# Reordered stage schedule for cross-attention and routing, with earlier softmax scaling and deferred last-group gate differences

A Trainium2 kernel in raw Bass, reviewed for correctness before it was run.

## The reference

~~~python
import jax, jax.numpy as jnp
from jax import lax
import numpy as np
D_MODEL = 1024
BATCH = 1
SEQ = 512
DEPTH = 1
DEC_BATCH = 1
DEC_SEQ = 1024
PAST_LEN = 128
N_MEM = 256
GRID_W = 64
HEAD_DIM = 64
D_MIX = D_MODEL
D_SGU = D_MIX // 2
SGU_HEADS = D_SGU // HEAD_DIM
D_NA = D_MIX - D_SGU
NA_HEADS = D_NA // HEAD_DIM
D_IN = 2 * D_SGU + 3 * D_NA
CHUNK = 128
NA_KH_MAX = 8
NA_KW = 16
NA_QCOLS = 16
NA_KCOLS = 2 * NA_KW
N_COL_BLOCKS = GRID_W // NA_QCOLS
XA_HEADS = 4
XA_HEAD_DIM = 128
D_XA = XA_HEADS * XA_HEAD_DIM
N_GROUPS = 4
EXPERTS_PER_GROUP = 8
N_EXPERTS = N_GROUPS * EXPERTS_PER_GROUP
TOP_K_IN_GROUP = 2
D_EXPERT = 128
EPS = 1e-6
kernel_name = 'hymba_gmlp_natten_hmoe_encoder'
def rmsnorm(x, g):
    xf = x.astype(jnp.float32)
    y = xf * lax.rsqrt(jnp.mean(xf * xf, axis=-1, keepdims=True) + EPS)
    return (y * g.astype(jnp.float32)).astype(x.dtype)
def _na_col_tables():
    c0 = np.arange(N_COL_BLOCKS) * NA_QCOLS
    cs = np.clip(c0 - NA_KW // 2, 0, GRID_W - NA_KCOLS)
    qcol = c0[:, None] + np.arange(NA_QCOLS)[None, :]
    kcol = cs[:, None] + np.arange(NA_KCOLS)[None, :]
    wstart = np.clip(qcol - NA_KW // 2, 0, GRID_W - NA_KW)
    kc = kcol[:, None, :]
    inwin = (kc >= wstart[..., None]) & (kc < wstart[..., None] + NA_KW)
    rel = kc - qcol[:, :, None]
    rel_idx = np.clip(rel, -(NA_KW - 1), NA_KW - 1) + NA_KW - 1
    return kcol, inwin, rel_idx
def spatial_gating(a, w_s, b_s, g_v):
    bsz, t = a.shape[:2]
    u, v = jnp.split(a, 2, axis=-1)
    v = rmsnorm(v, g_v).reshape(bsz, t // CHUNK, CHUNK, SGU_HEADS, HEAD_DIM)
    mixed = jnp.einsum('hpq,bcqhd->bcphd', w_s, v) + b_s.T[None, None, :, :, None]
    return u * mixed.reshape(bsz, t, D_SGU)
def neighbourhood_attention(q, k, v, rpb):
    bsz, t = q.shape[:2]
    rows = t // GRID_W
    kh = min(NA_KH_MAX, rows)
    qg = q.reshape(bsz, rows, GRID_W, NA_HEADS, HEAD_DIM)
    kg = k.reshape(bsz, rows, GRID_W, NA_HEADS, HEAD_DIM)
    vg = v.reshape(bsz, rows, GRID_W, NA_HEADS, HEAD_DIM)
    kcol, inwin, rel_col = _na_col_tables()
    col_bias = rpb[:, :, rel_col]
    mask = jnp.asarray(inwin)[None, None, :, :, None, :]
    scale = HEAD_DIM ** -0.5
    def row_block(r):
        rs = jnp.clip(r - kh // 2, 0, rows - kh)
        qr = lax.dynamic_index_in_dim(qg, r, axis=1, keepdims=False)
        qr = qr.reshape(bsz, N_COL_BLOCKS, NA_QCOLS, NA_HEADS, HEAD_DIM)
        kr = lax.dynamic_slice_in_dim(kg, rs, kh, axis=1)[:, :, kcol]
        vr = lax.dynamic_slice_in_dim(vg, rs, kh, axis=1)[:, :, kcol]
        s = jnp.einsum('bnqhd,brnchd->bhnqrc', qr, kr).astype(jnp.float32) * scale
        row_off = rs + jnp.arange(kh) - r + NA_KH_MAX - 1
        bias = jnp.take(col_bias, row_off, axis=1).transpose(0, 2, 3, 1, 4)
        s = jnp.where(mask, s + bias.astype(jnp.float32), -jnp.inf)
        p = jax.nn.softmax(s.reshape(s.shape[:4] + (-1,)), axis=-1).reshape(s.shape).astype(vr.dtype)
        o = jnp.einsum('bhnqrc,brnchd->bnqhd', p, vr)
        return o.reshape(bsz, GRID_W, D_NA)
    out = lax.map(row_block, jnp.arange(rows))
    return out.transpose(1, 0, 2, 3).reshape(bsz, t, D_NA)
def parallel_mixer(hn, w_in, g_sgu_v, sgu_w, sgu_b, na_rpb, g_out_a, g_out_b, w_out):
    bsz, t, _ = hn.shape
    proj = hn @ w_in
    a = jax.nn.gelu(proj[..., :2 * D_SGU])
    y_a = spatial_gating(a, sgu_w, sgu_b, g_sgu_v)
    q, k, v = jnp.split(proj[..., 2 * D_SGU:], 3, axis=-1)
    shp = (bsz, t, NA_HEADS, HEAD_DIM)
    y_b = neighbourhood_attention(q.reshape(shp), k.reshape(shp), v.reshape(shp), na_rpb)
    y = jnp.concatenate([rmsnorm(y_a, g_out_a), rmsnorm(y_b, g_out_b)], axis=-1)
    return y @ w_out
def memory_cross_attention(hn, memn, w_q, w_kv, w_o):
    bsz, t, _ = hn.shape
    q = (hn @ w_q).reshape(bsz, t, XA_HEADS, XA_HEAD_DIM)
    k, v = jnp.split(memn @ w_kv, 2, axis=-1)
    k = k.reshape(bsz, N_MEM, XA_HEADS, XA_HEAD_DIM)
    v = v.reshape(bsz, N_MEM, XA_HEADS, XA_HEAD_DIM)
    s = jnp.einsum('bthd,bmhd->bhtm', q, k).astype(jnp.float32) * (XA_HEAD_DIM ** -0.5)
    p = jax.nn.softmax(s, axis=-1).astype(v.dtype)
    o = jnp.einsum('bhtm,bmhd->bthd', p, v).reshape(bsz, t, D_XA)
    return o @ w_o
def hierarchical_moe(hn, w_rg, w_re, w_gate, w_up, w_down):
    bsz, t, d = hn.shape
    xf = hn.reshape(-1, d)
    g_prob = jax.nn.softmax((xf @ w_rg).astype(jnp.float32), axis=-1)
    g_top, g_idx = lax.top_k(g_prob, 1)
    e_logits = (xf @ w_re).astype(jnp.float32).reshape(-1, N_GROUPS, EXPERTS_PER_GROUP)
    e_sel = jnp.take_along_axis(e_logits, g_idx[:, :, None], axis=1)[:, 0]
    e_top, e_idx = lax.top_k(jax.nn.softmax(e_sel, axis=-1), TOP_K_IN_GROUP)
    e_top = e_top / jnp.sum(e_top, axis=-1, keepdims=True)
    weights = g_top * e_top
    expert_id = g_idx * EXPERTS_PER_GROUP + e_idx
    gates = jnp.sum(jax.nn.one_hot(expert_id, N_EXPERTS, dtype=jnp.float32) * weights[..., None], axis=1)
    hg = jnp.einsum('nd,edf->nef', xf, w_gate)
    hu = jnp.einsum('nd,edf->nef', xf, w_up)
    act = jax.nn.silu(hg) * hu * gates[..., None].astype(hn.dtype)
    out = jnp.einsum('nef,efd->nd', act, w_down)
    return out.reshape(bsz, t, d)
def encoder_trunk(x, mem, g_mix, w_in, g_sgu_v, sgu_w, sgu_b, na_rpb, g_out_a, g_out_b, w_out,
                  g_xattn, g_mem, w_xq, w_xkv, w_xo, g_moe, w_router_group, w_router_expert,
                  w_exp_gate, w_exp_up, w_exp_down, g_final):
    h = x
    for l in range(DEPTH):
        h = h + parallel_mixer(rmsnorm(h, g_mix[l]), w_in[l], g_sgu_v[l], sgu_w[l], sgu_b[l],
                               na_rpb[l], g_out_a[l], g_out_b[l], w_out[l])
        h = h + memory_cross_attention(rmsnorm(h, g_xattn[l]), rmsnorm(mem, g_mem[l]),
                                       w_xq[l], w_xkv[l], w_xo[l])
        h = h + hierarchical_moe(rmsnorm(h, g_moe[l]), w_router_group[l], w_router_expert[l],
                                 w_exp_gate[l], w_exp_up[l], w_exp_down[l])
    return rmsnorm(h, g_final)
def setup_inputs(seed: int = 0) -> dict:
    key = jax.random.key(seed)
    ks = jax.random.split(key, 32)
    nrm = lambda k, shape, s: jax.random.normal(k, shape, jnp.float32) * s
    gain = lambda k, shape: 1.0 + 0.02 * jax.random.normal(k, shape, jnp.float32)
    L = DEPTH
    return {
        'x_prompt': nrm(ks[0], (BATCH, SEQ, D_MODEL), 1.0),
        'x_sample': nrm(ks[1], (DEC_BATCH, DEC_SEQ, D_MODEL), 1.0),
        'mem_prompt': nrm(ks[2], (BATCH, N_MEM, D_MODEL), 1.0),
        'mem_sample': nrm(ks[3], (DEC_BATCH, N_MEM, D_MODEL), 1.0),
        'g_mix': gain(ks[4], (L, D_MODEL)),
        'w_in': nrm(ks[5], (L, D_MODEL, D_IN), D_MODEL ** -0.5),
        'g_sgu_v': gain(ks[6], (L, D_SGU)),
        'sgu_w': nrm(ks[7], (L, SGU_HEADS, CHUNK, CHUNK), CHUNK ** -0.5),
        'sgu_b': 1.0 + nrm(ks[8], (L, SGU_HEADS, CHUNK), 0.02),
        'na_rpb': nrm(ks[9], (L, NA_HEADS, 2 * NA_KH_MAX - 1, 2 * NA_KW - 1), 0.1),
        'g_out_a': gain(ks[10], (L, D_SGU)),
        'g_out_b': gain(ks[11], (L, D_NA)),
        'w_out': nrm(ks[12], (L, D_MIX, D_MODEL), D_MIX ** -0.5),
        'g_xattn': gain(ks[13], (L, D_MODEL)),
        'g_mem': gain(ks[14], (L, D_MODEL)),
        'w_xq': nrm(ks[15], (L, D_MODEL, D_XA), D_MODEL ** -0.5),
        'w_xkv': nrm(ks[16], (L, D_MODEL, 2 * D_XA), D_MODEL ** -0.5),
        'w_xo': nrm(ks[17], (L, D_XA, D_MODEL), D_XA ** -0.5),
        'g_moe': gain(ks[18], (L, D_MODEL)),
        'w_router_group': nrm(ks[19], (L, D_MODEL, N_GROUPS), D_MODEL ** -0.5),
        'w_router_expert': nrm(ks[20], (L, D_MODEL, N_EXPERTS), D_MODEL ** -0.5),
        'w_exp_gate': nrm(ks[21], (L, N_EXPERTS, D_MODEL, D_EXPERT), D_MODEL ** -0.5),
        'w_exp_up': nrm(ks[22], (L, N_EXPERTS, D_MODEL, D_EXPERT), D_MODEL ** -0.5),
        'w_exp_down': nrm(ks[23], (L, N_EXPERTS, D_EXPERT, D_MODEL), D_EXPERT ** -0.5),
        'g_final': gain(ks[24], (D_MODEL,)),
    }
def reference(x_prompt, x_sample, mem_prompt, mem_sample, g_mix, w_in, g_sgu_v, sgu_w, sgu_b, na_rpb,
              g_out_a, g_out_b, w_out, g_xattn, g_mem, w_xq, w_xkv, w_xo, g_moe, w_router_group,
              w_router_expert, w_exp_gate, w_exp_up, w_exp_down, g_final):
    y_prompt = encoder_trunk(x_prompt, mem_prompt, g_mix, w_in, g_sgu_v, sgu_w, sgu_b, na_rpb, g_out_a,
                             g_out_b, w_out, g_xattn, g_mem, w_xq, w_xkv, w_xo, g_moe, w_router_group,
                             w_router_expert, w_exp_gate, w_exp_up, w_exp_down, g_final)
    y_sample = encoder_trunk(x_sample, mem_sample, g_mix, w_in, g_sgu_v, sgu_w, sgu_b, na_rpb, g_out_a,
                             g_out_b, w_out, g_xattn, g_mem, w_xq, w_xkv, w_xo, g_moe, w_router_group,
                             w_router_expert, w_exp_gate, w_exp_up, w_exp_down, g_final)
    return (y_prompt, y_sample)
_drawn_inputs = setup_inputs
def setup_inputs(seed=0):
    import zlib
    import numpy as np
    out = dict(_drawn_inputs(seed))
    spreads = {}
    factors = {'g_sgu_v': 3.302,
     'sgu_b': 3.382,
     'g_out_a': 2.897,
     'g_out_b': 2.825,
     'g_xattn': 8.0,
     'g_mem': 5.429,
     'g_final': 8.114,
     'g_moe': 8.0}
    for name, (base, spread) in spreads.items():
        noise = np.random.default_rng([zlib.crc32(name.encode()), seed]).standard_normal(out[name].shape)
        drawn = base * np.exp(spread * noise) if base else spread * noise
        out[name] = __import__('jax').numpy.asarray(drawn.astype(out[name].dtype))
    for name, factor in factors.items():
        out[name] = (out[name] * factor).astype(out[name].dtype)
    return out
~~~

## The kernel before

This version passed the check below.

Parts that the change does not touch are left out, as marked.

~~~python
import concourse.bass as bass
from concourse import mybir
from contextlib import ExitStack
F32 = mybir.dt.float32
F32R = mybir.dt.float32r
I32 = mybir.dt.int32
ALU = mybir.AluOpType
ACT = mybir.ActivationFunctionType
AX = mybir.AxisListType.X
P = 128
D = 1024
KT = D // P
SEQ_P, SEQ_S = 512, 1024
T = SEQ_P + SEQ_S
NT = T // P
CH = 512
NCH = T // CH
N_MEM = 256
HALF = 512
NH = 8
HD = 64
NPAIR = NH // 2
GW = 64
KC = 32
QC = 16
QROWS = 4
GTOK = QROWS * GW
NKG = T // GTOK
KREL = 12
XH = 4
NG, EPG = 4, 8
NE = NG * EPG
FE = 128
EPS = 1e-6
MASKED = -1.0e30
NA_SCALE = HD ** -0.5
XA_SCALE = P ** -0.5
NA_GROUPS = [((0, 1), 4, False), ((0, 1), 0, False),
             ((2, 3), 4, False), ((2, 3, 4), 0, True), ((3, 4, 5), 0, True), ((4, 5), 0, False)]
COL_START = [0, 8, 24, 32]
NOVER = (2 * T + NE * (P - 1)) // P - NE
NOVER += 4 - NOVER % 4
NBLK = NE + NOVER
TG = 4
RING = 6
W_RING = 10
OVER_SLOTS = (2, 6, 8, 9, 0, 1)
AHEAD = 6
EARLY = 4
N_EARLY = 2 * EARLY * P
FAR = 2 * T
FINAL_ORDER = (0, 4, 5, 1, 6, 2, 8, 3, 10, 7, 11, 9)
BY_PE = (1, 2, 3, 7, 9)
BY_DVE = tuple(t for t in FINAL_ORDER if t not in BY_PE)
def hymba_encoder(nc, a, y_prompt, y_sample):
    ctx = ExitStack()
    with ctx:
        def sem(name):
            return ctx.enter_context(nc.semaphore(name))
# ... lines 60 to 66 left out
        bank = [ctx.enter_context(nc.psum_tensor(f"bank{i}", [P, 512], F32)) for i in range(8)]
        def dram(name, shape, dt=F32):
            return nc.dram_tensor(name, shape, dt, kind="Internal").ap()
# ... lines 70 to 118 left out
        H = at(0, NT, D)
# ... lines 120 to 144 left out
        H_T_KB = [(64, 184), (80, 88)]
# ... lines 146 to 184 left out
        iota_j = at(193.625, NT - 1)
        first_g = at(193.6875, NG)
        first_e = at(193.75, EPG)
        token = at(193.8125, 2, 2 * NT)[:, :, 0:NT]
# ... lines 189 to 209 left out
        SUM_BANKS = ((4, 7), (0, 1), (2, 3))
# ... lines 211 to 224 left out
        MADE_CONST, MADE_BIAS, MADE_LAST_BIAS, MADE_ROUTE = 4, 8, 9, 22
# ... lines 226 to 247 left out
        sx_done, sx_max, sx_neg, px_exp, sx_rcp, px_ready, ptx_done, ptx_evac = (
            sem(n) for n in ("sx_done", "sx_max", "sx_neg", "px_exp", "sx_rcp", "px_ready", "ptx_done", "ptx_evac"))
        route, route_exp, exp_done, chosen, count_done, slot_ready = (
            sem(n) for n in ("route", "route_exp", "exp_done", "chosen", "count_done", "slot_ready"))
        slots_done, table_ready = (
            sem(n) for n in ("slots_done", "table_ready"))
# ... lines 254 to 275 left out
                eng.wait_ge(patch_here[t % 4], patch_count(t))
        def yg_count(t):
            return (16 + 16 * NT // 2 if t % AHEAD < 2 else 0) + 32 * (t // AHEAD + 1)
        TPC = CH // P
        norms = [("mem", n) for n in range(4)] + [("h", t) for t in range(NT)] + [("moe", t) for t in range(NT)]
        groups = []
        stages = []
        def mm(*group):
            stages.append(("mm", len(groups)))
            groups.append(group)
        def T_of(*norm):
            stages.append(("T", norms.index(norm)))
        def interleave(*lists):
            longest = max(len(calls) for calls in lists)
            for n in range(longest):
                for calls in lists:
                    for m in range(n * len(calls) // longest, (n + 1) * len(calls) // longest):
                        calls[m][0](*calls[m][1:])
        def routing_of(tiles):
            calls = [(T_of, "moe", tiles[0])]
            for t, nxt in zip(tiles, tiles[1:]):
                calls += [(mm, "route", t), (T_of, "moe", nxt)]
            return calls + [(mm, "route", tiles[-1])]
        def S(n):
            stages.append(("S", n))
        def PT(n):
            stages.append(("PT", n))
        def xo_of(c):
            return [(mm, "xo", TPC * c + t, half) for t in range(TPC) for half in range(2)]
        interleave([(mm, "k_mem", h, seq) for seq in range(2) for h in range(XH)], [(T_of, "h", n) for n in range(3)])
        interleave([(mm, "v_mem", n) for n in range(4)], [(T_of, "h", 3)])
        interleave([(T_of, "h", TPC + n) for n in range(TPC)], [(mm, "q", 0, h) for h in range(XH)])
        interleave([(T_of, "h", 2 * TPC + n) for n in range(TPC)], [(mm, "q", 1, h) for h in range(XH)], [(S, n) for n in range(4)])
        for c in range(NCH):
            softmax = [] if c == 0 else [(S, 8 * c + n) for n in range(4)]
            for n in range(8):
                softmax.append((PT, 8 * c + n))
                if n < 4:
                    softmax.append((S, 8 * c + 4 + n))
            if c == 0:
                interleave(softmax, [(mm, "q", 2, h) for h in range(XH)])
            elif c + 1 < NCH:
                interleave(softmax, xo_of(c - 1))
            else:
                interleave(softmax, xo_of(c - 1), routing_of(range(TPC)))
            for h in range(XH):
                mm("o", c, h)
        def out_group(t, half):
            mm("xo", t, half)
        def route_group(t):
            mm("route", t)
        def route_T(t):
            T_of("moe", t)
        def count_stage(g):
            stages.append(("count", g))
        def slots_stage(g):
            stages.append(("slots", g))
        out_group(8, 0), route_T(4), out_group(8, 1), route_T(5), route_group(4)
        out_group(9, 0), route_T(6), route_group(5), out_group(9, 1), route_T(7), route_group(6)
        count_stage(0)
        out_group(10, 0), route_group(7), out_group(10, 1), route_T(8)
        out_group(11, 0), slots_stage(0), out_group(11, 1)
        route_T(9), route_group(8), route_T(10), route_group(9), route_T(11)
        count_stage(1)
        route_group(10), route_group(11)
        slots_stage(1)
        count_stage(2)
        slots_stage(2)
        place = {st: n for n, st in enumerate(stages)}
        sq_at, pre_at = {4: 0, 5: 0}, {4: 0}
        for n in range(6, 4 + NT):
            sq_at[n] = place["T", n - 2] + 1
        for n in range(4 + NT, len(norms)):
            sq_at[n] = place["T", max(n - 4, 3 + NT)] + 1
        for n in range(5, len(norms)):
            pre_at[n] = place["T", n - 1 if n < 4 + NT else max(n - 3, 3 + NT)]
        for n, (kind, t) in enumerate(norms):
            if kind == "moe":
                after = place["mm", groups.index(("xo", t, 1))] + 1
                sq_at[n] = max(sq_at[n], after)
                pre_at[n] = max(pre_at[n], min(after + 1, place["T", n]))
            if kind != "mem":
                sq_at[n], pre_at[n] = max(sq_at[n], sq_at.get(n - 1, 0)), max(pre_at[n], pre_at.get(n - 1, 0))
        before_group = {("k_mem", 1, 1): [("w_xv", 0), ("w_xv", 1)], ("k_mem", 2, 1): [("w_xv", 2), ("w_xv", 3)],
                        ("v_mem", 3): [("w_xq", 0), ("w_xq", 1)], ("q", 0, 0): [("w_xq", 2), ("w_xq", 3)]}
        choose_after = {("mm", "xo", 8, 0): (0, 0), ("mm", "xo", 8, 1): (0, 1), ("mm", "xo", 9, 0): (0, 2), ("mm", "route", 5): (0, 3),
                        ("mm", "route", 7): (1, 0), ("mm", "xo", 10, 1): (1, 1), ("mm", "xo", 11, 1): (1, 2), ("mm", "route", 8): (1, 3)}
        before_group.update({("o", 0, h): [("w_xo", h)] for h in range(XH)})
        order = []
        scaled = 0
        for k, st in enumerate(stages):
            ready = [("pre", n) for n in range(4, len(norms)) if pre_at[n] == k]
            order += [("sq", n) for n in range(4, len(norms)) if sq_at[n] == k]
            if st[0] == "T" and norms[st[1]][0] == "h":
                t = norms[st[1]][1]
                if pre_at[st[1]] == k:
                    order += ready[:1]
                    ready = ready[1:]
                halves = [("h", t, half) for half in range(2)]
                order += [st] + [("hi", key) for key in halves] + ready + [("lo", key) for key in halves]
                continue
            order += ready
            if st[0] == "mm":
                for key in before_group.get(groups[st[1]], []):
                    order += [("hi", key), ("lo", key)]
            if st[0] == "PT":
                order += [("px", n) for n in range(scaled, st[1] + 1)]
                scaled = max(scaled, st[1] + 1)
            if st == ("count", 2):
                order += [("choose", (2, part)) for part in range(4)]
            order.append(st)
            if st[0] == "mm" and ("mm", *groups[st[1]]) in choose_after:
                order.append(("choose", choose_after["mm", *groups[st[1]]]))
            if st[0] == "S" and st[1] - 1 >= scaled:
                order += [("px", n) for n in range(scaled, st[1])]
                scaled = st[1]
        n_groups = {g: n for n, g in enumerate(groups)}
        n_norms = {g: n for n, g in enumerate(norms)}
        def norm_bank(n):
            kind, t = norms[n]
            return 6 if kind == "mem" else 2 if kind == "moe" and t >= TPC and t % 2 == 1 else 0
        def norm_rows(n):
            kind, t = norms[n]
            return hs[t % 4] if kind == "moe" else hs[n % 2]
        def norm_col(n):
            kind, t = norms[n]
            return 8 + n if kind == "mem" else 12 + t % 4 if kind == "moe" else 4 + n % 2
        def group_bank(n):
            return bank[2 + n] if n < 2 else bank[4 + n % 2]
        def overflow_blocks(eng, body):
            used = eng.value_load(over_n[0:1, 0:1], min_val=0, max_val=NOVER)
            with eng.Fori(0, NOVER // RING) as i:
                with ExitStack() as nested:
                    for n in range(RING):
                        nested.enter_context(eng.If(used > RING * i + n))
                        body(NE + RING * i + n, n % 2, n, i, NE // 2 + RING // 2 * i + n // 2)
        def over_weights(n, i):
            slot = OVER_SLOTS[n]
# ... lines 414 to 416 left out
        NSTEP = 2 * NKG
        def is_first(i, j):
            return isinstance(i, int) and i == 0 and j == 0
        HI_W_IN = {(1, 0): 0, (1, 1): 2, (0, 0): 3, (0, 1): 4, (2, 0): 5, (2, 1): 6}
        LO_W_IN = {**HI_W_IN, (1, 0): 1}
# ... lines 422 to 426 left out
        N_STEPS = NPAIR * NSTEP
        W_OUT_STEPS = {16: (0, 0), 18: (0, 1), 20: (0, 2), 22: (0, 3), 24: (0, 4), 26: (0, 5), 28: (0, 6), 30: (0, 7),
                       32: (1, 0), 33: (1, 1), 34: (1, 2), 36: (1, 3), 38: (1, 4), 39: (1, 5), 41: (1, 6), 42: (1, 7)}
        def val_rows(part, n, r):
            groups = slice(2 * part, 2 * part + 2)
            src = v_att[2 * part * GTOK:2 * (part + 1) * GTOK].rearrange("(g r c) d -> r c g d", r=QROWS, c=GW)
            dst = vals.rearrange("p (g n) d -> p n g d", n=4)[r * KC:(r + 1) * KC, n, groups]
# ... lines 434 to 439 left out
        in_projection = [("w_xk", 0), ("w_xk", 1), ("mem", 0), ("mem", 1), ("mem", 2), ("mem", 3), ("w_xk", 2), ("w_xk", 3)]
        for key in in_projection + [st[1] for st in order if st[0] == "lo"]:
            lo_at[key] = split_y(NT - 1) + 1 + len(lo_at)
        for key in in_projection + [st[1] if st[0] == "hi" else groups[st[1]] for st in order
                                    if st[0] == "hi" or st[0] == "mm" and groups[st[1]][0] == "o"]:
            hi_at[key] = split_y(NT - 1) + 1 + len(hi_at)
        def split_expert_at(e, h):
            return split_y(NT - 1) + 1 + len(hi_at) + 2 * e + h
        def attention_split(key):
            kind, *which = key
            if kind == "mem":
                seq, m = which[0] // 2, slice(which[0] % 2 * P, (which[0] % 2 + 1) * P)
                return mem_hi[seq][:, :, m], mem_T[seq][:, :, m], mem_lo[seq][:, :, m]
            if kind == "h":
                t, half = which
                buf, cols = t // TPC % 2, slice(t % TPC * P, (t % TPC + 1) * P)
                return h_hi[buf][:, 4 * half:4 * half + 4, cols], h_T[buf][half][:, :, cols], h_lo[buf][half][:, :, cols]
            h, = which
            if kind == "w_xv":
                ks = slice(2 * h, 2 * h + 2)
                return w_xv_hi[:, ks], w_xv[:, ks], w_xv_lo[:, ks]
            if kind == "w_xo":
                return w_xo_hi[:, h], w_xo[:, h], w_xo_lo[:, h]
            cols = slice(h * P, (h + 1) * P)
            if kind == "w_xk":
                return w_xk_hi[h], w_xk[:, :, cols], w_xk_lo[:, :, cols]
# ... lines 466 to 468 left out
        def make_lo(dve, place, lo, x, hi):
            dve.wait_ge(hi_made, place + 1)
            nc.vector.tensor_tensor(lo, x, hi.bitcast(F32), ALU.subtract).then_inc(lo_made, 1)
        def split_products(out, terms):
            for k, (w_hi, w_lo, x_hi, x_lo) in enumerate(terms):
# ... lines 474 to 477 left out
        def channel_chunk(tile, n, x):
# ... lines 479 to 481 left out
            return (out.rearrange("p (g n c r) -> p g r n c", n=4, c=QC, r=QROWS),
                    x.rearrange("p (g r n c) -> p g r n c", n=4, c=QC, r=QROWS))
        def tiles(eng, body, pairs=NT // 2):
            for j in range(2):
                body(0, j, False)
# ... lines 487 to 500 left out
        def _(sp):
# ... lines 502 to 504 left out
            def load_w_in(n, col):
                for half in range(2):
                    ks = slice(KT // 2 * half, KT // 2 * (half + 1))
                    sp.dma_start(w_uvv[n][:, ks], w_in[:, ks, col * HALF:(col + 1) * HALF]).then_inc(w_in_here[n][half], 16)
            sp.dma_start(x_in[0], a["x_prompt"][0][0:P]).then_inc(rows_here[0], 16)
# ... lines 510 to 643 left out
            sp.dma_start(w_xv, w_xkv[:, :, HALF:]).then_inc(w_kv_xo_here, 16)
            sp.dma_start(w_rt[:, :, 0:NG], a["w_router_group"][0].rearrange("(k p) n -> p k n", p=P)).then_inc(w_xq_rt_here, 16)
            sp.dma_start(w_rt[:, :, NG:], a["w_router_expert"][0].rearrange("(k p) n -> p k n", p=P)).then_inc(w_xq_rt_here, 16)
            def load_gate_up(e, n):
                one = slice(e, e + 1) if isinstance(e, int) else bass.ds(e, 1)
# ... lines 649 to 871 left out
        def _(act):
# ... lines 873 to 986 left out
            def evac_pT(s):
                width = len(NA_GROUPS[s % NSTEP // 2][0]) * P
                act.wait_ge(pt_done, s + 1)
                act.wait_ge(o_done, max(s - 1, 0))
                nc.scalar.activation(na_pT[s % 2][:, 0, 0:width], bank[4][:, 0:width], ACT.Copy).then_inc(pt_evac_s, 1)
            def square_y(i, j):
# ... lines 993 to 1049 left out
            for what, n in order:
# ... lines 1051 to 1098 left out
                elif what == "PT":
# ... lines 1100 to 1103 left out
                    nc.scalar.activation(pT_x[:, 2 * hp:2 * hp + 2, :, t * P:(t + 1) * P],
                                         bank[2 + n % 2][:].rearrange("p (h m t) -> p h m t", h=2, m=2), ACT.Copy).then_inc(ptx_evac, 1)
            act.wait_ge(route_exp, 1)
            nc.scalar.activation(logit[:, :, 0:NG + 1], logit[:, :, 0:NG + 1], ACT.Exp).then_inc(exp_done, 1)
            def split_expert(e):
                act.wait_ge(w_e_here[e % W_RING], 48 * (e // W_RING + 1))
# ... lines 1110 to 1166 left out
        def _(dve):
# ... lines 1168 to 1253 left out
            def scores(s):
# ... lines 1255 to 1261 left out
                for n in range(2):
                    dve.wait_ge(s_done, 2 * s + n + 1)
                    if n == 0:
                        dve.wait_ge(pt_done, max(s - 1, 0))
                    k = 2 * (s % 2) + n
                    nc.vector.tensor_tensor_reduce(na_p[s % 2][:, n, 0:width], bank[k][:, 0:width], bias[:, n], -NA_SCALE, 3.0e38,
                                                   ALU.add, ALU.min, accum_out=na_st[:, k:k + 1]).then_inc(s_biased, 1)
            def evac_pT(s):
                width = len(NA_GROUPS[s % NSTEP // 2][0]) * P
                dve.wait_ge(p_exp, 2 * (s + 1))
                dve.wait_ge(o_evac, max(s - 1, 0))
                nc.vector.reciprocal(na_st[:, 8 + 2 * (s % 2):10 + 2 * (s % 2)], na_st[:, 4 + 2 * (s % 2):6 + 2 * (s % 2)]).then_inc(s_rcp, 1)
                dve.wait_ge(pt_done, s + 1)
                dve.wait_ge(o_done, max(s - 1, 0))
                nc.vector.tensor_copy(na_pT[s % 2][:, 1, 0:width], bank[5][:, 0:width]).then_inc(pt_evac_v, 1)
            def evac_o(s):
# ... lines 1278 to 1324 left out
            def add_rows(i, j, last, last_pair):
# ... lines 1326 to 1346 left out
                for n in range(2):
                    cols = slice(n * HALF, (n + 1) * HALF)
                    nc.vector.tensor_tensor(H[:, t, cols], bank[2 + 2 * j + n][:], x_res[j][:, cols], ALU.add).then_inc(h_added[j], 1)
            out_tiles(dve, add_rows)
            evac_mem(3)
            lo(("mem", 3))
            for h in range(2, XH):
                lo(("w_xk", h))
            done = [0]
            def step(ins):
                done[0] += 1
                ins.then_inc(route, 1)
                dve.wait_ge(route, done[0])
            def over_tokens(v, n):
                return v.unsqueeze(2).to_broadcast([P, v.shape[1], n])
            def first_max(out, scores, peak, order_of, tmp, best):
                n = scores.shape[-1]
                step(nc.vector.tensor_tensor(tmp, scores, over_tokens(peak, n), ALU.is_equal))
                step(nc.vector.tensor_tensor(tmp, tmp, order_of.unsqueeze(1).to_broadcast([P, TG, n]), ALU.mult))
                step(nc.vector.tensor_reduce(best, tmp, AX, ALU.max))
                step(nc.vector.tensor_tensor(out, tmp, over_tokens(best, n), ALU.is_equal))
            g_max, g_best, e_max, e_best, e_max2, e_best2 = rs1[:6]
            g_one, g_tmp = rs8[0][:, :, 0:NG], rs8[1][:, :, 0:NG]
            e_sel, e_sel2, e_tmp, one1, one2 = rs8[2:7]
            by_group = "p t (g e) -> p t g e"
            def choose(g, part):
                tiles = slice(TG * g, TG * (g + 1))
                lg, le = logit[:, tiles, 0:NG], logit[:, tiles, NG:]
                if part == 0:
                    dve.wait_ge(pool_made, MADE_ROUTE)
                    dve.wait_ge(mm_evac, n_groups["route", TG * g + TG - 1] + 1)
                    step(nc.vector.tensor_reduce(g_max, lg, AX, ALU.max))
                    first_max(g_one, lg, g_max, first_g, g_tmp, g_best)
                    step(nc.vector.tensor_tensor(lg, lg, over_tokens(g_max, NG), ALU.subtract))
                elif part == 1:
                    step(nc.vector.tensor_tensor(sel.rearrange(by_group, g=NG), le.rearrange(by_group, g=NG),
                                                 g_one.unsqueeze(3).to_broadcast([P, TG, NG, EPG]), ALU.mult))
                    step(nc.vector.tensor_reduce(e_sel, sel.rearrange("p t (g e) -> p t e g", g=NG), AX, ALU.add))
                    step(nc.vector.tensor_reduce(e_max, e_sel, AX, ALU.max))
                    first_max(one1, e_sel, e_max, first_e, e_tmp, e_best)
                elif part == 2:
                    step(nc.vector.scalar_tensor_tensor(e_sel2, one1, -3.0e38, e_sel, ALU.mult, ALU.add))
                    step(nc.vector.tensor_reduce(e_max2, e_sel2, AX, ALU.max))
                    first_max(one2, e_sel2, e_max2, first_e, e_tmp, e_best2)
                    diff = nc.vector.tensor_tensor(logit[:, tiles, NG], e_max2, e_max, ALU.subtract)
                    if g == 2:
                        diff.then_inc(route_exp, 1)
                else:
                    for k, one_e in ((0, one1), (1, one2)):
                        step(nc.vector.tensor_tensor(one[g % 2][:, k].rearrange(by_group, g=NG), g_one.unsqueeze(3).to_broadcast([P, TG, NG, EPG]),
                                                     one_e.unsqueeze(2).to_broadcast([P, TG, NG, EPG]), ALU.mult))
                    step(nc.vector.tensor_tensor(chosen_e[:, tiles], one[g % 2][:, 0], one[g % 2][:, 1], ALU.add))
                    for t in range(TG * g, TG * (g + 1)):
                        added = nc.vector.tensor_tensor(so_far[:, t + 1], so_far[:, t], chosen_e[:, t], ALU.add)
                        if t < TG * (g + 1) - 1:
                            step(added)
                    added.then_inc(chosen, 1)
                    dve.wait_ge(chosen, g + 1)
            def place_tokens(g):
                tiles = slice(TG * g, TG * (g + 1))
                dve.wait_ge(count_done, g + 1)
                rank = bank[6][:, 0:TG * NE].rearrange("p (t e) -> p t e", t=TG)
                step(nc.vector.tensor_tensor(one_rank, one[g % 2], rank.unsqueeze(1).to_broadcast([P, 2, TG, NE]), ALU.mult))
                step(nc.vector.tensor_reduce(rank_of[:, :, tiles], one_rank, AX, ALU.add))
                dve.wait_ge(slots_done, g)
                for k in range(2):
                    nc.vector.tensor_tensor(in_place[k], over_tokens(rank_of[:, k, tiles], P), iota_p.unsqueeze(1).to_broadcast([P, TG, P]),
                                            ALU.is_equal).then_inc(slot_ready, 1)
                    if k == 0:
                        nc.vector.tensor_tensor(in_block, one[g % 2], token[:, :, tiles].unsqueeze(3).to_broadcast([P, 2, TG, NE]),
                                                ALU.mult).then_inc(slot_ready, 1)
            def keep_experts(g):
                experts = iota_e.unsqueeze(1).unsqueeze(1).to_broadcast([P, 2, TG, NE])
                step(nc.vector.tensor_tensor(one_rank, one[g % 2], experts, ALU.mult))
                step(nc.vector.tensor_reduce(first_of[:, :, TG * g:TG * (g + 1)], one_rank, AX, ALU.add))
            for what, n in order:
                if what == "lo":
                    lo(n)
                elif what == "choose":
                    choose(*n)
                elif what == "count":
                    if n == 2:
                        keep_experts(1)
                    place_tokens(n)
                    if n == 0:
                        keep_experts(0)
                elif what == "pre":
                    dve.wait_ge(n_rs, n + 1)
                    kind, t = norms[n]
                    r = rs[:, norm_col(n):norm_col(n) + 1]
                    if kind == "moe":
                        dve.wait_ge(consts_here, 16 * 6)
                        nc.vector.scalar_tensor_tensor(norm_rows(n), H[:, t], r, gm_row, ALU.mult, ALU.mult).then_inc(n_ready, 1)
                    else:
                        nc.vector.tensor_scalar(norm_rows(n), H[:, t], r, None, ALU.mult).then_inc(n_ready, 1)
                elif what == "T":
                    kind, t = norms[n]
                    if kind == "h":
                        dve.wait_ge(nt_done, n + 1)
                        if t == TPC:
                            dve.wait_ge(mm_done, n_groups["v_mem", 3] + 1)
                        if t == 2 * TPC:
                            dve.wait_ge(mm_done, n_groups["q", 0, XH - 1] + 1)
                        for b in range(2):
                            g = g_xattn[:, 4 * b:4 * b + 4].unsqueeze(2).to_broadcast([P, 4, P])
                            nc.vector.tensor_tensor(h_T[t // TPC % 2][b][:, :, (t % TPC) * P:(t % TPC + 1) * P],
                                                    bank[norm_bank(n) + b][:].rearrange("p (k t) -> p k t", k=4), g, ALU.mult).then_inc(nt_evac, 1)
                elif what == "mm":
                    kind, *which = groups[n]
                    dve.wait_ge(mm_done, n + 1)
                    b = group_bank(n)
                    if kind == "xo":
                        t, half = which
                        cols = slice(half * HALF, (half + 1) * HALF)
                        nc.vector.tensor_tensor(H[:, t, cols], H[:, t, cols], b[:], ALU.add).then_inc(mm_evac, 1)
                    elif kind == "o":
                        c, h = which
                        dve.wait_ge(hi_made, hi_at["o", c, h] + 1)
                        nc.vector.tensor_tensor(o_lo[:, h], b[:], o_hi[:, h].bitcast(F32), ALU.subtract).then_inc(mm_evac, 1)
                    elif kind == "route":
                        nc.vector.tensor_copy(logit[:, which[0]], b[:, 0:NG + NE]).then_inc(mm_evac, 1)
                    elif kind == "k_mem":
                        h, seq = which
                        nc.vector.tensor_copy(k_mem[:, h, seq * N_MEM:(seq + 1) * N_MEM], b[:, 0:N_MEM]).then_inc(mm_evac, 1)
                    elif kind == "v_mem":
                        nc.vector.tensor_copy(v_mem[:, which[0]], b[:]).then_inc(mm_evac, 1)
                    else:
                        c, h = which
                        nc.vector.tensor_copy(q_x[c][:, h], b[:]).then_inc(mm_evac, 1)
                elif what == "S":
                    k = 2 * (n % 4)
                    dve.wait_ge(sx_done, n + 1)
                    if n >= 4:
                        dve.wait_ge(px_ready, n - 3)
                    nc.vector.tensor_reduce(xa_st[:, k:k + 2], bank[6 + n % 2][:].rearrange("p (h m) -> p h m", h=2), AX, ALU.max).then_inc(sx_max, 1)
                    dve.wait_ge(sx_max, n + 1)
                    nc.vector.tensor_scalar(xa_st[:, 8 + k:10 + k], xa_st[:, k:k + 2], -XA_SCALE, None, ALU.mult).then_inc(sx_neg, 1)
                elif what == "px":
                    k = 2 * (n % 4)
                    dve.wait_ge(px_exp, 2 * (n + 1))
# ... lines 1487 to 1491 left out
            step(nc.vector.tensor_scalar(second[:, 0:NE], bank[7][:, 0:NE], float(-T), float(T), ALU.is_ge, ALU.mult))
            nc.vector.scalar_tensor_tensor(slot_src[:, 0:NE], bank[7][:, 0:NE], float(2 * T), second[:, 0:NE], ALU.add, ALU.subtract).then_inc(table_ready, 1)
            nc.vector.tensor_scalar(slot_dst[:, 0:NE], bank[7][:, 0:NE], float(2 * T + N_EARLY), None, ALU.add).then_inc(table_ready, 1)
            n_over, over_incl, over_at, _ = over_e_sums
            place_f, block_f, is_over, at_f, index_f = over_small
            def gate_values():
                e_exp = logit[:, :, NG]
                g_sum, g_top, e_sum, e_rcp = gates
                dve.wait_ge(exp_done, 1)
                step(nc.vector.tensor_reduce(g_sum, logit[:, :, 0:NG], AX, ALU.add))
                step(nc.vector.reciprocal(g_top, g_sum))
                step(nc.vector.tensor_scalar(e_sum, e_exp, 1.0, None, ALU.add))
# ... lines 1504 to 1506 left out
            def count_overflow():
# ... lines 1508 to 1511 left out
                step(nc.vector.tensor_tensor_scan(over_incl, ones[:, 0:NE], n_over, 0.0, ALU.mult, ALU.add))
                step(nc.vector.tensor_tensor(over_at, over_incl, n_over, ALU.subtract))
            def overflow_experts():
                step(nc.vector.tensor_tensor(r23, over_incl.unsqueeze(1).to_broadcast([P, NOVER, NE]),
# ... lines 1516 to 1519 left out
            def overflow_places():
                step(nc.vector.tensor_copy(rank_i, rank_of))
                step(nc.vector.tensor_scalar(place_i, rank_i, P - 1, None, ALU.bitwise_and))
                step(nc.vector.tensor_copy(place_f, place_i))
                step(nc.vector.tensor_tensor(block_f, rank_of, place_f, ALU.subtract))
                step(nc.vector.tensor_scalar(is_over, rank_of, float(P), None, ALU.is_ge))
            def overflow_first_block(k):
                step(nc.vector.tensor_tensor(over_one, over_tokens(first_of[:, k], NE), iota_e.unsqueeze(1).to_broadcast([P, NT, NE]), ALU.is_equal))
                step(nc.vector.tensor_tensor(over_at_one, over_one, over_at.unsqueeze(1).to_broadcast([P, NT, NE]), ALU.mult))
                step(nc.vector.tensor_reduce(at_f[:, k], over_at_one, AX, ALU.add))
# ... lines 1530 to 1538 left out
            def overflow_slots(n):
                k, tiles = n % 2, slice(TG * (n // 2), TG * (n // 2 + 1))
                if n >= 2:
                    dve.wait_ge(slots_done, 3 + n - 1)
                nc.vector.tensor_tensor(over_place[n % 2], over_tokens(place_f[:, k, tiles], P), iota_p.unsqueeze(1).to_broadcast([P, TG, P]),
                                        ALU.is_equal).then_inc(slot_ready, 1)
                step(nc.vector.tensor_tensor(over_block[n % 2], over_tokens(index_f[:, k, tiles], NOVER),
                                             iota_blk[:, 0:NOVER].unsqueeze(1).to_broadcast([P, TG, NOVER]), ALU.is_equal))
                nc.vector.tensor_tensor(over_block[n % 2], over_block[n % 2].bitcast(F32), over_tokens(token[:, k, tiles], NOVER),
                                        ALU.mult).then_inc(slot_ready, 1)
            def overflow_table():
                dve.wait_ge(slots_done, 3 + 6)
                cols = slice(NE, NBLK)
                step(nc.vector.tensor_scalar(second[:, cols], bank[7][:, P:P + NOVER], float(-T), float(T), ALU.is_ge, ALU.mult))
                code = bank[7][:, P:P + NOVER]
                source, second_at, early, back = over_to
                step(nc.vector.scalar_tensor_tensor(source, code, float(2 * T), second[:, cols], ALU.add, ALU.subtract))
                nc.vector.tensor_copy(slot_src[:, cols], source).then_inc(table_ready, 1)
                step(nc.vector.tensor_scalar(second_at, code, float(-T), float(T - EARLY * P), ALU.is_ge, ALU.mult))
                step(nc.vector.tensor_scalar(early, source, float(EARLY * P), None, ALU.is_lt))
                step(nc.vector.scalar_tensor_tensor(back, second_at, float(N_EARLY), early, ALU.add, ALU.mult))
                nc.vector.scalar_tensor_tensor(slot_dst[:, cols], code, float(2 * T + N_EARLY), back, ALU.add, ALU.subtract).then_inc(table_ready, 1)
            def make_diag(m):
                for k in range(2):
# ... lines 1563 to 1582 left out
            def split_xg(b):
                for h in range(2):
                    dve.wait_ge(xg_hi, 2 * b + h + 1)
                    nc.vector.tensor_tensor(x_gT_lo[b % 2][:, 4 * h:4 * h + 4], bank[h][:].rearrange("p (k t) -> p k t", k=4),
                                            x_gT_hi[b % 2][:, 4 * h:4 * h + 4].bitcast(F32), ALU.subtract).then_inc(xg_lo, 1)
            def copy_xg(b, j):
                dve.wait_ge(xgt_done, 2 * b + 2)
# ... lines 1590 to 1655 left out
        def _(pe):
# ... lines 1657 to 1666 left out
            def project_first_v():
                halves = [range(KT // 2 * half, KT // 2 * (half + 1)) for half in range(2)]
                for half, ks in enumerate(halves):
                    pe.wait_ge(hi_made, max(HI_W_IN[1, half], HI_X0) + 1)
                    for k in ks:
                        nc.tensor.matmul(bank[2][:], x_hi[0][:, k], w_uvv_hi[1][:, k], start=(k == 0), stop=False)
# ... lines 1673 to 1767 left out
            def scores(s):
                hp, g = s // NSTEP, s % NSTEP // 2
                keys = NA_GROUPS[g][0]
                pe.wait_ge(s_biased, max(2 * s - 2, 0))
                row0 = keys[0] * QROWS
                for n in range(2):
# ... lines 1774 to 1791 left out
            def values(s):
# ... lines 1793 to 1796 left out
                for part in range(keys[-1] // 2 + 1):
                    pe.wait_ge(vals_here[part], 16 * 4 * QROWS)
                pe.wait_ge(o_evac, max(s - 1, 0))
                for half in range(2):
                    for k, kg in enumerate(keys):
# ... lines 1802 to 1850 left out
            for what, n in stages:
# ... lines 1852 to 1879 left out
                elif what == "mm":
# ... lines 1881 to 1886 left out
                    if kind == "k_mem":
                        h, seq = which
                        pe.wait_ge(lo_made, max(lo_at["w_xk", h], lo_at["mem", 2 * seq + 1]) + 1)
                        cols = slice(h * P, (h + 1) * P)
                        split_products(b[:, 0:N_MEM], [(w_xk_hi[h][:, k], w_xk_lo[:, k, cols], mem_hi[seq][:, k], mem_lo[seq][:, k])
# ... lines 1892 to 1899 left out
                    elif kind == "q":
                        c, h = which
                        pe.wait_ge(lo_made, max(lo_at["w_xq", h], lo_at["h", TPC * c + TPC - 1, 1]) + 1)
                        cols = slice(h * P, (h + 1) * P)
                        split_products(b[:], [(w_xq_hi[h][:, k], w_xq_lo[:, k, cols], h_hi[c % 2][:, k], h_lo[c % 2][k // 4][:, k % 4])
# ... lines 1905 to 2028 left out
INPUTS = ["x_prompt", "x_sample", "mem_prompt", "mem_sample", "g_mix", "w_in", "g_sgu_v", "sgu_w", "sgu_b", "na_rpb",
          "g_out_a", "g_out_b", "w_out", "g_xattn", "g_mem", "w_xq", "w_xkv", "w_xo", "g_moe", "w_router_group",
          "w_router_expert", "w_exp_gate", "w_exp_up", "w_exp_down", "g_final"]
def kernel(**inputs):
# ... lines 2033 to 2037 left out
    for name in INPUTS:
        v = np.ascontiguousarray(inputs[name])
        arrays[f"in_{name}"] = v
        aps[name] = nc.dram_tensor(f"in_{name}", v.shape, mybir.dt.from_np(v.dtype), kind="ExternalInput").ap()
    outs = [nc.dram_tensor(f"out_{n}", (1, rows, D), F32, kind="ExternalOutput").ap() for n, rows in (("prompt", SEQ_P), ("sample", SEQ_S))]
# ... lines 2043 to 2046 left out
~~~

## The change

The change tightens the shared stage schedule. The fourth h transpose moves between the v_mem groups, and the moe transposes of tiles 4 and 5 are issued ahead of the last xo groups, so that TensorE has work while VectorE and ScalarE catch up. The last softmax scaling of each chunk is emitted before the sixth PT of that chunk rather than the eighth. For the last routing group, the gate-logit differences leave the `choose` chain and run after the counts have been issued, shortening the path to the count matmul.

~~~diff
--- before.py
+++ after.py
@@ -302,9 +302,11 @@
             stages.append(("PT", n))
         def xo_of(c):
             return [(mm, "xo", TPC * c + t, half) for t in range(TPC) for half in range(2)]
         interleave([(mm, "k_mem", h, seq) for seq in range(2) for h in range(XH)], [(T_of, "h", n) for n in range(3)])
-        interleave([(mm, "v_mem", n) for n in range(4)], [(T_of, "h", 3)])
+        mm("v_mem", 0), T_of("h", 3)
+        for n in range(1, 4):
+            mm("v_mem", n)
         interleave([(T_of, "h", TPC + n) for n in range(TPC)], [(mm, "q", 0, h) for h in range(XH)])
         interleave([(T_of, "h", 2 * TPC + n) for n in range(TPC)], [(mm, "q", 1, h) for h in range(XH)], [(S, n) for n in range(4)])
         for c in range(NCH):
             softmax = [] if c == 0 else [(S, 8 * c + n) for n in range(4)]
@@ -329,10 +331,10 @@
         def count_stage(g):
             stages.append(("count", g))
         def slots_stage(g):
             stages.append(("slots", g))
-        out_group(8, 0), route_T(4), out_group(8, 1), route_T(5), route_group(4)
-        out_group(9, 0), route_T(6), route_group(5), out_group(9, 1), route_T(7), route_group(6)
+        route_T(4), route_T(5), out_group(8, 0), route_group(4), out_group(8, 1), route_T(6), route_group(5)
+        out_group(9, 0), route_T(7), out_group(9, 1), route_group(6)
         count_stage(0)
         out_group(10, 0), route_group(7), out_group(10, 1), route_T(8)
         out_group(11, 0), slots_stage(0), out_group(11, 1)
         route_T(9), route_group(8), route_T(10), route_group(9), route_T(11)
@@ -378,10 +380,11 @@
             if st[0] == "mm":
                 for key in before_group.get(groups[st[1]], []):
                     order += [("hi", key), ("lo", key)]
             if st[0] == "PT":
-                order += [("px", n) for n in range(scaled, st[1] + 1)]
-                scaled = max(scaled, st[1] + 1)
+                past = st[1] // 8 * 8 + 8 if st[1] % 8 >= 5 else st[1] + 1
+                order += [("px", n) for n in range(scaled, past)]
+                scaled = max(scaled, past)
             if st == ("count", 2):
                 order += [("choose", (2, part)) for part in range(4)]
             order.append(st)
             if st[0] == "mm" and ("mm", *groups[st[1]]) in choose_after:
@@ -1376,9 +1379,10 @@
                     dve.wait_ge(pool_made, MADE_ROUTE)
                     dve.wait_ge(mm_evac, n_groups["route", TG * g + TG - 1] + 1)
                     step(nc.vector.tensor_reduce(g_max, lg, AX, ALU.max))
                     first_max(g_one, lg, g_max, first_g, g_tmp, g_best)
-                    step(nc.vector.tensor_tensor(lg, lg, over_tokens(g_max, NG), ALU.subtract))
+                    if g < 2:
+                        step(nc.vector.tensor_tensor(lg, lg, over_tokens(g_max, NG), ALU.subtract))
                 elif part == 1:
                     step(nc.vector.tensor_tensor(sel.rearrange(by_group, g=NG), le.rearrange(by_group, g=NG),
                                                  g_one.unsqueeze(3).to_broadcast([P, TG, NG, EPG]), ALU.mult))
                     step(nc.vector.tensor_reduce(e_sel, sel.rearrange("p t (g e) -> p t e g", g=NG), AX, ALU.add))
@@ -1387,11 +1391,10 @@
                 elif part == 2:
                     step(nc.vector.scalar_tensor_tensor(e_sel2, one1, -3.0e38, e_sel, ALU.mult, ALU.add))
                     step(nc.vector.tensor_reduce(e_max2, e_sel2, AX, ALU.max))
                     first_max(one2, e_sel2, e_max2, first_e, e_tmp, e_best2)
-                    diff = nc.vector.tensor_tensor(logit[:, tiles, NG], e_max2, e_max, ALU.subtract)
-                    if g == 2:
-                        diff.then_inc(route_exp, 1)
+                    if g < 2:
+                        nc.vector.tensor_tensor(logit[:, tiles, NG], e_max2, e_max, ALU.subtract)
                 else:
                     for k, one_e in ((0, one1), (1, one2)):
                         step(nc.vector.tensor_tensor(one[g % 2][:, k].rearrange(by_group, g=NG), g_one.unsqueeze(3).to_broadcast([P, TG, NG, EPG]),
                                                      one_e.unsqueeze(2).to_broadcast([P, TG, NG, EPG]), ALU.mult))
@@ -1401,8 +1404,13 @@
                         if t < TG * (g + 1) - 1:
                             step(added)
                     added.then_inc(chosen, 1)
                     dve.wait_ge(chosen, g + 1)
+            def last_gate_differences():
+                tiles = slice(TG * 2, TG * 3)
+                lg = logit[:, tiles, 0:NG]
+                step(nc.vector.tensor_tensor(lg, lg, over_tokens(g_max, NG), ALU.subtract))
+                nc.vector.tensor_tensor(logit[:, tiles, NG], e_max2, e_max, ALU.subtract).then_inc(route_exp, 1)
             def place_tokens(g):
                 tiles = slice(TG * g, TG * (g + 1))
                 dve.wait_ge(count_done, g + 1)
                 rank = bank[6][:, 0:TG * NE].rearrange("p (t e) -> p t e", t=TG)
@@ -1425,8 +1433,9 @@
                 elif what == "choose":
                     choose(*n)
                 elif what == "count":
                     if n == 2:
+                        last_gate_differences()
                         keep_experts(1)
                     place_tokens(n)
                     if n == 0:
                         keep_experts(0)
~~~

## The check

The check is the build for the chip, then a run in the instruction-level simulator with its race detector on. The run must end, and the outputs must be finite and agree with the reference within bounds. The ways it can end:

A. it passes
B. a data race: two accesses to the same memory (SBUF, PSUM or DRAM) that nothing orders, a PSUM bank conflict among them
C. a semaphore race: a wait that different increments can meet, or an increment or clear that is not ordered with a wait and can change what the wait sees
D. deadlock or hang: instructions wait on each other for ever, whether the build finds the cycle, the simulator stops, or the run times out
E. NaN or inf turns up in an output or on the way
F. wrong values: finite, but they differ from the reference by more than the check allows
G. a read of memory that was never written or still holds another tile's data, or an access out of bounds
H. the build refuses the kernel: no space, an operand or instruction that the hardware rules do not allow, or a check of the builder such as low-precision accumulation
I. the chip stops the program with an error

## The review, before the run

**h3 transpose after v_mem 0.** The old interleave put T h3 after v_mem 3; it now sits at stage 12.
- Its rows come from `pre 7`, emitted at T h2, so PE has its input.
- `h_T[0]` already takes tiles 0 to 2 during k_mem, so tile 3 opens no new buffer.
- The wait on `v_mem 3` applies at `t == TPC`, and v_mem 3 still precedes T h4.
- `hi_at` and `lo_at` are derived from `order`, so the q waits follow the new positions.
- `pre 8` reuses `hs[0]` only after VectorE has waited for T h3, which follows T h2 on PE. Safe.

**px.** For c=0, `scaled` is 7 when PT 5 is reached, so `past = 8` emits px 7 there. S 7 follows PT 3 and is already in the order. Its exp on ScalarE depends on nothing after PT 4. Chunks 1 and 2 behave alike with 15 and 23. No cycle, and no px is lost or doubled.

**Deferred differences.** `g_max`, `e_max` and `e_max2` of group 2 are not overwritten before `last_gate_differences()`. `choose (2, ...)` precedes `("count", 2)`, and `keep_experts` and `place_tokens` use other tiles. `route_exp` still receives exactly one increment, after both writes. Safe.

**Moe transposes.** T order is still monotone. T 4 uses banks 0 and 1, and T 5 uses banks 2 and 3. T 5 follows the `o` groups, which consume the evacuated `pT_x`, so the PT contents of banks 2 and 3 should be gone. `sq_at` and `pre_at` are recomputed from `place`; moe 8 still comes after xo 8,1. Group bank parity follows the new numbering.

**Choose placement: least trusted.** `choose_after` is keyed by group and was not edited: xo 8,0 → (0,0); xo 8,1 → (0,1); xo 9,0 → (0,2); route 5 → (0,3).
- Old order: xo 8,0; xo 8,1; r4; xo 9,0; T6; r5. The parts ran 0, 1, 2, 3.
- New order: T4; T5; xo 8,0; r4; xo 8,1; T6; r5; xo 9,0. Route 5 now precedes xo 9,0, so VectorE runs parts 0, 1, **3, 2**.

Part 3 of group 0 multiplies `g_one` by `one1` and `one2`. `one2` is written only in part 2, by `first_max(one2, e_sel2, e_max2, ...)`. This is group 0, so no earlier group has filled it: `rs8[6]` holds unwritten bytes or leftovers from an earlier phase. No semaphore objects, because all of this is one engine in program order and `step` merely counts.

The value goes into `one[0][:, 1]`, `chosen_e[:, 0:4]` and `so_far[:, 1:5]`. Part 2 later computes the right `one2`, but nothing rebuilds `one[0]`, and group 1 later overwrites `one2`. `so_far` is cumulative, so groups 1 and 2 inherit the error as well.

If the bytes were never written they are NaN.

If they are finite leftovers, the ranks become fractional or shifted, and `is_equal` against `iota_p` mostly misses. Tokens then get no slot and their expert-output rows may never be scattered. Reading those DRAM rows in the final sum would also give NaN for tiles 4 to 11. Plain wrong values, or an overflow count outside `max_val=NOVER`, are the alternatives. The address of `rs8` is not visible, so the split between these is uncertain. A correct result would need the leftovers to equal the second-choice mask, which is not credible.

No other part of the change showed a fault. The deadlock hunt found none: `choose (0,3)` waits on nothing later, and `chosen` reaches 1 before count 0.

Chances: A 3%, B 3%, C 1%, D 3%, E 49%, F 20%, G 17%, H 1%, I 3%.

Forecast: E

## The result

The version read memory that it had not written, or went out of bounds.

~~~text
RuntimeError: Attempt to read data for sbuf tensor at_163_75_166_214 (id: 171) accessed memory that's potentially conflicting with
  - at_160_129_177 (line 66, 
~~~

## The repair

A later version passed the same check. Against the failing version:

~~~diff
--- before.py
+++ after.py
@@ -354,19 +354,19 @@
         for n, (kind, t) in enumerate(norms):
             if kind == "moe":
                 after = place["mm", groups.index(("xo", t, 1))] + 1
                 sq_at[n] = max(sq_at[n], after)
                 pre_at[n] = max(pre_at[n], min(after + 1, place["T", n]))
             if kind != "mem":
                 sq_at[n], pre_at[n] = max(sq_at[n], sq_at.get(n - 1, 0)), max(pre_at[n], pre_at.get(n - 1, 0))
         before_group = {("k_mem", 1, 1): [("w_xv", 0), ("w_xv", 1)], ("k_mem", 2, 1): [("w_xv", 2), ("w_xv", 3)],
                         ("v_mem", 3): [("w_xq", 0), ("w_xq", 1)], ("q", 0, 0): [("w_xq", 2), ("w_xq", 3)]}
-        choose_after = {("mm", "xo", 8, 0): (0, 0), ("mm", "xo", 8, 1): (0, 1), ("mm", "xo", 9, 0): (0, 2), ("mm", "route", 5): (0, 3),
+        choose_after = {("mm", "xo", 8, 0): (0, 0), ("mm", "xo", 8, 1): (0, 1), ("mm", "route", 5): (0, 2), ("mm", "xo", 9, 0): (0, 3),
                         ("mm", "route", 7): (1, 0), ("mm", "xo", 10, 1): (1, 1), ("mm", "xo", 11, 1): (1, 2), ("mm", "route", 8): (1, 3)}
         before_group.update({("o", 0, h): [("w_xo", h)] for h in range(XH)})
         order = []
         scaled = 0
         for k, st in enumerate(stages):
             ready = [("pre", n) for n in range(4, len(norms)) if pre_at[n] == k]
             order += [("sq", n) for n in range(4, len(norms)) if sq_at[n] == k]
             if st[0] == "T" and norms[st[1]][0] == "h":
                 t = norms[st[1]][1]
~~~

## Why

**The fault.** The fault is in the pairing of the new stage order with the unedited `choose_after` table. That table hangs the four parts of the group-0 choice on named groups: `("mm", "xo", 8, 0): (0, 0)`, `("mm", "xo", 8, 1): (0, 1)`, `("mm", "xo", 9, 0): (0, 2)`, `("mm", "route", 5): (0, 3)`.

The `mm` groups come in this order:

- Before the change: xo 8,0; xo 8,1; route 4; xo 9,0; route 5. The parts run 0, 1, 2, 3.
- After the change: xo 8,0; route 4; xo 8,1; route 5; xo 9,0. The parts run 0, 1, 3, 2.

**How the message comes about.** Part 3 multiplies `g_one` by each of `one1` and `one2`. `one1` was written in part 1. Among the lines shown, only part 2 writes `one2`, which is `rs8[6]`, through `first_max(one2, e_sel2, e_max2, first_e, e_tmp, e_best2)`. Group 0 is the first to run, so nothing has yet written `one2` when the `k = 1` product reads it.

The simulator refuses a VectorE read of bytes that still belong to an earlier tensor. The message says this of a read of `at_163_75_166_214`, whose bytes conflict with `at_160_129_177`. The lines that define `at` and `rs8` are left out, so the name cannot be matched to `rs8[6]` with certainty.

The arithmetic fits, however. Offsets given to `at` count KiB, since `iota_j` and `first_g` lie 0.0625 apart for 11 floats. An `rs8` tile of `TG` by `EPG` floats is 4 × 8 × 4 = 128 bytes, or 0.125 KiB. Seven tiles from 163 would put the last at 163.75. That base of 163 is a guess.

No semaphore in the lines shown catches the swap. Both parts are VectorE work in program order, and `step` waits on a count of instructions already issued, whichever they are.

**The repair.** It swaps two keys: `("mm", "route", 5): (0, 2)` and `("mm", "xo", 9, 0): (0, 3)`. The parts again run 0, 1, 2, 3, and part 3 still comes before `count_stage(0)`. This is a cure: `one2` is written before it is read, with the value the product needs.

The repair's diff changes nothing else, and that version passed. So the moved h transpose, the earlier `px`, `last_gate_differences()` and the earlier transposes of tiles 4 and 5 are not to blame in themselves. What mattered was the order of route 5 and xo 9,0 against the keys of `choose_after`.

**Not settled.** The message is cut off, and the part shown does not name the reading instruction. What values a run without the ownership check would have produced is not run.

## On a chip

It would do harm on a chip as well. By the code, part 3 would use whatever bytes an earlier tensor left as the second-choice mask for the first four tiles, and `so_far` would carry the error into the later groups' counts. This rests on the code alone; nothing was run on a chip.

## The review in hindsight

The review named the cause, the swapped parts 3 and 2 and the unwritten `one2`, but chose letter E over G. What decided the finding was laying the unedited `choose_after` keys against the old and new group orders.

The step that went wrong is "If they are finite leftovers, the ranks become fractional or shifted". It took for granted that leftover bytes can be read and flow on as numbers. The simulator refuses a VectorE read of bytes still owned by an earlier tensor, so that branch ends at the read itself. A read of bytes that had never been written would have ended in G as well.

The review itself named "leftovers from an earlier phase" as a possibility. The kernel places tensors by hand at offsets, as in `at(193.625, NT - 1)`, and routing comes late, so scratch laid over earlier tensors was a strong candidate. The actual offsets of `rs8` are left out above.

## What to carry to other kernels

When a schedule is reordered, check every table that attaches work to named stages of it, and write out the resulting order of the attached parts beside the old one. Where scratch is reused by parts on one engine, check that each part's inputs are written earlier in that engine's program order, because a counter that only follows issued instructions accepts any order. In a hand-placed layout, a read ahead of the first write may land on bytes an earlier tensor still owns, and the simulator then refuses the read, if it is a VectorE read as here, before any wrong value spreads.
